# Hybrid block step: conv mLSTM, gated spatial branch, output projection, gated FFN

A Trainium2 kernel in Tile, and a series of changes to it. Each change is traced through the code, then its result is given.

The kernel runs one block over 1024 prompt tokens and 32 sample tokens: a norm, input projections, a causal convolution with an mLSTM of four heads, a gated spatial branch, an output projection and a gated feed-forward. Weights arrive by `SP.dma_start` into `wp` tiles, are split into F32R high and low parts, and are multiplied against split operands into PSUM tiles `acc`, which per-job `evac` functions empty. `run_all` walks the job list with loads and splits issued ahead, while generators such as `mlstm` wait in the `fill` queue and advance one step per `tick`. Wide activations live in 34 slots of tag `s`, small tiles in pool `mp`, and intermediates such as `b_d` and `sig_d` pass through DRAM. The framework derives the semaphores from the order in which the code reads and writes each tile, and a slot is reused once its earlier tile's accesses are done.

## The inputs

The reference program's inputs, by name, type and shape:

~~~text
x_prompt: float32 [1, 1024, 1024]
x_sample: float32 [8, 4, 1024]
state_conv: float32 [1, 8, 3, 2048]
state_C: float32 [1, 8, 4, 256, 256]
state_n: float32 [1, 8, 4, 256]
state_m: float32 [1, 8, 4]
g_norm1: float32 [1, 1024]
w_in: float32 [1, 1024, 8200]
b_i: float32 [1, 4]
b_f: float32 [1, 4]
ln_g: float32 [1, 1024]
ln_b: float32 [1, 1024]
w_s: float32 [1, 4, 128, 128]
b_s: float32 [1, 4, 128]
conv_w: float32 [1, 4, 2048]
conv_b: float32 [1, 2048]
hn_g: float32 [1, 1024]
b_gate: float32 [1, 2, 1024]
w_proj_a: float32 [1, 1024, 1024]
w_proj_b: float32 [1, 1024, 1024]
w_out: float32 [1, 1024, 1024]
g_norm2: float32 [1, 1024]
w_ffn_in: float32 [1, 1024, 5632]
w_ffn_out: float32 [1, 2816, 1024]
g_final: float32 [1024]
~~~

## The kernel

This version passes the check below. Parts that the changes do not touch are left out, as marked.

~~~python
from collections import deque
from contextlib import ExitStack, nullcontext
import concourse.bass as bass
import concourse.tile as tile
from concourse import mybir
from concourse._compat import with_exitstack
from concourse.masks import make_identity
F32 = mybir.dt.float32
F32R = mybir.dt.float32r
AF = mybir.ActivationFunctionType
ALU = mybir.AluOpType
P = 128
D = 1024
TP = 1024
TS = 32
T = TP + TS
KT = D // P
H = 4
DH = 256
CW = 352
NB = 8
LT = 4
DFF = 2816
NF = DFF // P
EPS = 1e-6
NEG = -3.0e38
NWARM = 20
NCST = 4
REDO = (6, 7)
SLOTS = 34
SLOT_W = 1088
COL = dict(u=0, vg=8, q=16, k=24, v=32, o=40, ga=48, gb=56)
# ... lines 33 to 41 left out
):
    nc = tc.nc
    PE, V, A, G, SP = nc.tensor, nc.vector, nc.scalar, nc.gpsimd, nc.sync
    sp = ctx.enter_context(tc.tile_pool(name="slots", bufs=SLOTS))
    wp = ctx.enter_context(tc.tile_pool(name="wp", bufs=2))
    cp = ctx.enter_context(tc.tile_pool(name="cp", bufs=1))
    mp = ctx.enter_context(tc.tile_pool(name="mp", bufs=2))
    pa = ctx.enter_context(tc.tile_pool(name="pa", bufs=2, space=bass.MemoryType.PSUM))
    pm = ctx.enter_context(tc.tile_pool(name="pm", bufs=2, space=bass.MemoryType.PSUM))
    dp = ctx.enter_context(tc.tile_pool(name="dp", bufs=1, space=bass.MemoryType.DRAM))
    def S(name, dt=F32):
        return sp.tile([P, SLOT_W], dt, tag="s", name=name)
    def bank(name):
        return pm.tile([P, 512], F32, tag="sm", name=name)
    def f(ap):
        return ap.bitcast(F32)
    sig_d = [dp.tile([KT, P, T], F32, name=f"sig{i}_d") for i in range(2)]
    a_d = dp.tile([KT, P, T], F32, name="a_d")
    b_d = dp.tile([KT, P, T], F32, name="b_d")
    pm_d = dp.tile([KT, P, T], F32, name="pm_d")
    nm_d = dp.tile([36, P], F32, name="nm_d")
    wi_d = dp.tile([36, P], F32, name="wi_d")
    dec_d = dp.tile([64], F32, name="dec_d")
    qs_d = dp.tile([H, TS, DH], F32, name="qs_d")
    rs_d = dp.tile([9, P], F32, name="rs_d")
    idn = cp.tile([P, P], F32, name="idn")
    vec = cp.tile([P, 40], F32, name="vec")
    vall = cp.tile([P, 472], F32, name="vall")
    gbias, cvw, scT = vall[:, 0:8].unsqueeze(1), vall[:, 8:88], vall[:, 88:472]
    r01 = cp.tile([P, 2], F32, name="r01")
    gat = cp.tile([P, 9, 8], F32, name="gat")
    cols = cp.tile([P, 4, 36], F32, name="cols")
    decB = cp.tile([P, 64], F32, name="decB")
    decS = cp.tile([NB, H], F32, name="decS")
    maskneg = cp.tile([P, P], F32, name="maskneg")
    masks_s = cp.tile([TS, TS], F32, name="masks_s")
    bsel = cp.tile([TS, TS], F32, name="bsel")
    bm4 = cp.tile([P, NB], F32, name="bm4")
    ncol = cp.tile([P, 8], F32, name="ncol")
    wsS = cp.tile([TS, 4, TS], F32, name="wsS")
    ones = cp.tile([P, 1], F32, name="ones")
    def g1c(k): return vec[:, k:k + 1]
    def g2c(k): return vec[:, 8 + k:9 + k]
    def hnc(k): return vec[:, 16 + k:17 + k]
    def bgc(i, k): return vec[:, 24 + 8 * i + k:25 + 8 * i + k]
    fill = deque()
    def tick(n=1):
        for _ in range(n):
            if not fill:
                return
            try:
                next(fill[0])
            except StopIteration:
                fill.popleft()
    def drain():
        while fill:
            tick()
    def mm(out, l, r, start, stop):
        PE.matmul(out, l, r, start=start, stop=stop)
    def tr(out, in_):
        n = in_.shape[0]
        p0 = in_.start_partition if hasattr(in_, "start_partition") else 0
        PE.transpose(out, in_, idn[:n, :n])
    def rstd_cols(ss, n, name, scale=1.0 / D):
        w = ss.shape[1]
        v = mp.tile([P, 9], F32, tag="rs_v", name=name + "_v")
        V.tensor_scalar(v[:n, :w], ss, scale, EPS, op0=ALU.mult, op1=ALU.add)
        return rsqrt_cols(v[:n, :w], n, w, name)
    def rsqrt_cols(v, n, w, name):
        s = mp.tile([P, 9], F32, tag="rs_s", name=name + "_s")
        A.activation(s[:n, :w], v, AF.Sqrt)
        r = mp.tile([P, 9], F32, tag="rs_r", name=name + "_r")
        V.reciprocal(r[:n, :w], s[:n, :w])
        t = mp.tile([P, 9], F32, tag="rs_t", name=name + "_t")
        V.scalar_tensor_tensor(t[:n, :w], r[:n, :w], -0.5, r[:n, :w], op0=ALU.mult, op1=ALU.mult)
        V.tensor_tensor(t[:n, :w], t[:n, :w], v, op=ALU.mult)
        V.scalar_tensor_tensor(r[:n, :w], t[:n, :w], 1.5, r[:n, :w], op0=ALU.add, op1=ALU.mult)
        return r
    class Job:
        parts = ()
    class TJob(Job):
        def __init__(self, src, kt, opnd, evac, ticks=1):
            self.kt, self.opnd, self.evac, self.ticks = kt, opnd, evac, ticks
            self.hook = None
            self.parts = [(src, self)]
        def prep(self, i, raw):
            kt = self.kt
            self.wh = wp.tile([P, KT, P], F32R, tag="wh", name="wh")
            self.wl = wp.tile([P, KT, P], F32R, tag="wl", name="wl")
            A.activation(self.wh[:, :kt], raw[:, :kt], AF.Copy)
            V.tensor_tensor(self.wl[:, :kt], raw[:, :kt], f(self.wh[:, :kt]), op=ALU.subtract)
        def run(self):
            acc = pa.tile([P, 3, 512], F32, tag="acc", name="acc")
# ... lines 135 to 159 left out
    def fold(o, n):
        r = mp.tile([TS, 264], F32, tag="fold", bufs=1, name="fold")
        A.activation(r[:, :n], o[TS:2 * TS, :n], AF.Copy)
        V.tensor_tensor(r[:, :n], o[:TS, :n], r[:, :n], op=ALU.add)
        return r
    class AJob(Job):
        def __init__(self, col, opnd, evac, gates=False, ticks=1, after=None, pre=None, pool=False):
            self.opnd, self.evac, self.gates, self.ticks = opnd, evac, gates, ticks
            self.after, self.pre = after, pre
            self.n = 264 if gates else 256
            self.parts = [(w_in[col + i], self) for i in range(2)]
            self.hi = self.lo = None
            self.pool = pool
        def alloc(self):
            self.hi = [S("avh", F32R)[:, :1056].rearrange("p (k n) -> p k n", n=264) for _ in range(2)]
            self.lo = [S("avl", F32R)[:, :1056].rearrange("p (k n) -> p k n", n=264) for _ in range(2)]
        def prep(self, i, raw):
            if self.hi is None:
                self.alloc()
# ... lines 179 to 192 left out
        def run(self):
            n = self.n
            for g in range(3):
                acc = pa.tile([P, 3, 512], F32, tag="acc", name="acc_a")
# ... lines 197 to 208 left out
    class VStart(Job):
        def __init__(self):
            self.qs = [AJob(COL["v"] + 2 * q, hT, None, gates=(q == 1), pool=False) for q in range(2)]
            self.parts = [p for q in self.qs for p in q.parts]
            self.pre = None
        def prep(self, i, raw):
            self.qs[i // 2].prep(i % 2, raw)
        def run(self):
            vs = [new_v(h) for h in range(2)]
            accs = {}
            for t, q in [(t, q) for t in range(9) for q in range(2)]:
# ... lines 220 to 222 left out
                if q == 0:
                    accs[t] = pa.tile([P, 3, 512], F32, tag="acc", name="acc_v")
# ... lines 225 to 244 left out
    def add(job):
        jobs.append(job)
        for i, (src, j) in enumerate(job.parts):
            parts.append((src, job, i))
        job_end.append(len(parts))
    def load_to(n):
        while state["loaded"] < min(n, len(parts)):
            i = state["loaded"]
            src, job, _ = parts[i]
            raw = wp.tile([P, KT, P], F32, tag="wh" if i == 3 else "raw", bufs=2 if i == 3 else 3, name="raw")
            SP.dma_start(raw[:, :src.shape[1]], src)
            raws[i] = raw
            state["loaded"] += 1
    def prep_to(n):
        while state["prepped"] < min(n, len(parts)):
            i = state["prepped"]
            load_to(i + 1)
            _, job, j = parts[i]
            job.prep(j, raws.pop(i))
            state["prepped"] += 1
            load_to(min(i + 4, state["cap"]))
    def run_all(upto=None):
        upto = len(jobs) if upto is None else upto
        while state["run"] < upto:
            i = state["run"]
            n = i + 1
            while n < len(jobs) - 1 and not jobs[n].parts:
                n += 1
            prep_to(job_end[min(n, len(jobs) - 1) if i else 0])
            jobs[i].run()
            state["run"] += 1
    hT = [(S(f"hh{k}", F32R), S(f"hl{k}", F32R)) for k in range(KT)]
    def setup_consts():
        V.memset(ones, 1.0)
        warm = mp.tile([P, 1], F32, tag="ss", name="warm")
        A.activation(warm, ones, AF.Sqrt)
        make_identity(nc, idn)
        A.dma_start(vall, vecs)
        V.memset(gat, 0.0)
# ... lines 284 to 304 left out
    def load_x(t):
        n = P if t < 8 else TS
        xt[t] = wp.tile([P, D], F32, tag="wl", name=f"x{t}")
        SP.dma_start(xt[t][:n], x_nat[P * t:P * t + n])
    def load_xc(t):
        n = P if t < 8 else TS
        xc[t] = S(f"xc{t}")
        SP.dma_start(xc[t][:, :KT * n], x_tok[:, KT * P * t:KT * P * t + KT * n])
    def norm_x(grp):
        w = len(grp)
        cols_n = sum(P if t < 8 else TS for t in grp)
        ss = mp.tile([P, 2], F32, tag="ss", name="ss")
        if grp[-1] == 8:
            V.memset(ss, 1.0)
        for i, t in enumerate(grp):
            n = P if t < 8 else TS
            sq = mp.tile([P, D], mybir.dt.bfloat16, tag="cst", bufs=NCST, name="sq")
            with tc.issue_after(anchor[-1]) if anchor else nullcontext():
                A.activation(sq[:n], xt.pop(t)[:n], AF.Square, accum_out=ss[:n, i:i + 1])
        return rstd_cols(ss[:, :w], P, f"n1_{grp[0]}")
    def spread(grp, r):
        rb = bank("rb_ps")
        for i, t in enumerate(grp):
            n = P if t < 8 else TS
            rw = mp.tile([P, P], F32, tag="sT", name="rw")
            V.tensor_copy(rw[:n], r[:n, i:i + 1].to_broadcast([n, P]))
            mm(rb[:, P * i:P * i + n], rw[:n], idn[:n, :n], True, True)
        return rb
    def raw_split(t, k):
        hi, lo = (a[:, P * t:P * (t + 1)] for a in hT[k])
        x = xc[t][:, P * k:P * (k + 1)]
        A.activation(hi, x, AF.Copy, scale=g1c(k))
        V.scalar_tensor_tensor(lo, x, g1c(k), f(hi), op0=ALU.mult, op1=ALU.subtract)
    def split_x(grp, rb, k0, k1):
        c0 = P * grp[0]
        for k in range(k0, k1):
            hi, lo = hT[k]
            for i, t in enumerate(grp):
                n = P if t < 8 else TS
                x = xc[t][:, n * k:n * (k + 1)]
                V.scalar_tensor_tensor(x, x, g1c(k), rb[:, P * i:P * i + n], op0=ALU.mult, op1=ALU.mult)
                a = A.activation(hi[:, c0 + P * i:c0 + P * i + n], x, AF.Copy).ins
                if t > 1:
                    anchor.append(a)
                V.tensor_tensor(lo[:, c0 + P * i:c0 + P * i + n], x, f(hi[:, c0 + P * i:c0 + P * i + n]),
                                op=ALU.subtract)
                if t == 8:
                    G.tensor_copy(hi[:, T:T + TS], f(lo[:, TP:T]))
    vtiles = {}
    def new_v(h):
        vs = [S(f"v{h}_{g}")[:, :774].rearrange("p (j n) -> p j n", n=258) for g in range(3)]
        for g in range(3):
            G.memset(vs[g][:, :, 256:258], 1.0)
        vtiles[h] = vs
        return vs
    def v_evac(h):
        def ev(g, acc):
            vs = vtiles[h] if h in vtiles else new_v(h)
            n = 2 if g == 2 else 3
            A.activation(vs[g][:, 0:n, 0:256], acc[:, 0:n, 0:256], AF.Copy)
            if g == 2:
                G.tensor_copy(vs[g][:TS, 2, 0:256], fold(acc[:, 2], 256)[:, 0:256])
        return ev
    def conv_evac(kind, h, dt, dst):
        ct = 8 * kind + 2 * h + dt
        def ev(acc):
            raw = S("raw_qk")
            rs = raw[:, 1027:1083].rearrange("p (b s) -> p b s", s=7)
            G.memset(raw[:, 0:3], 0.0)
            G.tensor_copy(rs[:, :, 0:3],
                          scT[:, 24 * ct:24 * (ct + 1)].rearrange("p (b r) -> p b r", r=3))
            A.activation(raw[:, 3:707].rearrange("p (a c) -> p a c", c=CW), acc[:, 0:2, :CW], AF.Copy)
            A.activation(raw[:, 707:1027], acc[:, 2, 0:320], AF.Copy)
            A.activation(rs[:, :, 3:7], acc[:, 2, 320:352].rearrange("p (b t) -> p b t", t=LT), AF.Copy)
            c = S("qk")
            cs = c[:, TP:T].rearrange("p (b t) -> p b t", t=LT)
            def w(j):
                return cvw[:, 16 * j + ct:16 * j + ct + 1]
            A.activation(c[:, 0:704].rearrange("p (a c) -> p a c", c=CW), acc[:, 0:2, :CW], AF.Identity,
                         scale=w(3), bias=w(4))
            A.activation(c[:, 704:T], acc[:, 2, :CW], AF.Identity, scale=w(3), bias=w(4))
            for j in range(3):
                V.scalar_tensor_tensor(c[:, :TP], raw[:, j:j + TP], w(j), c[:, :TP],
                                       op0=ALU.mult, op1=ALU.add)
                V.scalar_tensor_tensor(cs, rs[:, :, j:j + 4], w(j), cs, op0=ALU.mult, op1=ALU.add)
            co = mp.tile([P, 27], F32, tag="co", name="co")
            G.tensor_copy(co[:, 0:3], raw[:, 1024:1027])
            G.tensor_copy(co[:, 3:27].rearrange("p (b r) -> p b r", r=3), rs[:, :, 4:7])
            A.activation(c[:, :T], c[:, :T], AF.Silu)
            dst[dt] = c
            SP.dma_start(conv_out[ct], co)
        return ev
    def o_evac(dst, dt):
        def ev(acc):
            so = S("so")
            A.activation(so[:, :T].rearrange("p (a c) -> p a c", c=CW), acc[:, :, :CW], AF.Sigmoid)
            dst[dt] = so
        return ev
    def sig_evac(i, k):
        def ev(acc):
            s = S("sig")
            A.activation(s[:, :T].rearrange("p (a c) -> p a c", c=CW), acc[:, :, :CW], AF.Sigmoid,
                         bias=bgc(i, k))
            SP.dma_start(sig_d[i][k], s[:, :T])
        return ev
    def gates():
        bc = [P, 9, 4]
        W = 36
        gs = S("gates")
        def v3(t):
            return t.rearrange("p (j h) -> p j h", h=4)
# ... lines 416 to 437 left out
        def row(R, i):
            return R[:, i * P:(i + 1) * P]
# ... lines 440 to 454 left out
        ab = mp.tile([1, 64], F32, tag="ab", bufs=1, name="ab")
        mrow = mp.tile([1, W], F32, tag="mrow", bufs=1, name="mrow")
# ... lines 457 to 470 left out
        stm = mp.tile([W, NB, 1], F32, tag="stm", bufs=1, name="stm")
        SP.dma_start(stm[32:W, :, 0], state_m)
        def grp(r):
            return r[32:W, 0:TS].rearrange("p (b t) -> p b t", t=LT)
# ... lines 475 to 482 left out
        V.tensor_tensor(t2[:W], Min[:W], M[:W], op=ALU.subtract)
        V.tensor_scalar(nM[:W], M[:W], -1.0, None, op0=ALU.mult)
        V.tensor_tensor(dcy[:W], Min[:W], ML[:W], op=ALU.subtract)
        A.activation(wi[:W], t2[:W], AF.Exp)
        A.activation(dcy[:W], dcy[:W], AF.Exp)
        SP.dma_start(nm_d, nM[:W])
        SP.dma_start(wi_d, wi[:W])
        SP.dma_start(dec_d[0:32].unsqueeze(1), dcy[:32, 0:1], allow_slow_non_contiguous=True)
        SP.dma_start(dec_d[32:64].rearrange("(h b) -> h b", b=NB), grp(dcy)[:, :, 0],
                     allow_slow_non_contiguous=True)
        SP.dma_start(decB, dec_d.unsqueeze(0).to_broadcast([P, 64]))
        SP.dma_start(decS, dec_d[32:64].rearrange("(h b) -> b h", b=NB), allow_slow_non_contiguous=True)
        yield
        yield
        ps = bank("gc_ps")
        for i, r in enumerate((g_, t0, t1, t2)):
            tr(ps[:, W * i:W * (i + 1)], r[:W])
        c2 = cols.rearrange("p a n -> p (a n)")
        V.tensor_copy(c2[:, 0:W], ps[:, 0:W])
        A.activation(c2[:, W:2 * W], ps[:, W:2 * W], AF.Exp)
        V.tensor_scalar(c2[:, W:2 * W], c2[:, W:2 * W], 0.0625, None, op0=ALU.mult)
        A.activation(c2[:, 2 * W:3 * W], ps[:, 2 * W:3 * W], AF.Exp, scale=-1.0)
        A.activation(c2[:, 3 * W:4 * W], ps[:, 3 * W:4 * W], AF.Exp)
        yield
    def colv(i, j, h, n=P):
        return cols[:n, i, 4 * j + h:4 * j + h + 1]
    def mlstm(h, q, k, so):
        E, wb = S("E"), S("wb")
        vs = vtiles.pop(h)
        def vt(j):
            return vs[j // 3][:, j % 3]
        for dst, src in ((E, nm_d), (wb, wi_d)):
            SP.dma_start(dst[:, :TP].rearrange("p (j t) -> p j t", t=P),
                         src[0:32].rearrange("(j h) t -> h j t", h=H)[h:h + 1].to_broadcast([P, 8, P]))
            SP.dma_start(dst[:, TP:T], src[32 + h:33 + h, 0:TS].to_broadcast([P, TS]))
        cst = {}
        def load_c(b):
            c = mp.tile([P, 2, DH], F32, tag="cst", bufs=NCST, name="cst")
            SP.dma_start(c, state_C[0, b, h].rearrange("(v p) d -> p v d", p=P))
            cst[b] = c
        E3 = E[:, :TP].rearrange("p (j t) -> p j t", t=P)
        V.tensor_tensor(E3, E3, maskneg.unsqueeze(1).to_broadcast([P, 8, P]), op=ALU.add)
        V.tensor_tensor(E[:TS, TP:T], E[:TS, TP:T], masks_s, op=ALU.add)
        for j in range(8):
            A.activation(E3[:, j], E3[:, j], AF.Exp, bias=colv(0, j, h))
        A.activation(E[:TS, TP:T], E[:TS, TP:T], AF.Exp, bias=colv(0, 8, h, TS))
        yield
        qk = {}
        Cx = [None, None, None]
        kts, vsp = {}, []
        def kt_part(g, n):
            if n == 0:
                kts[g] = S("kt")[:, :D].rearrange("p (j a c) -> p j a c", a=2, c=P)
            for i in range(8 * n, 8 * n + 8):
                dt, a, b = i // 16, i // 4 % 4, i % 4
                x = k[dt][32 * a:32 * a + 32, 512 * g:512 * (g + 1)].rearrange("p (j t) -> p j t", t=P)
                V.transpose(out=kts[g][32 * b:32 * b + 32, :, dt, 32 * a:32 * a + 32],
                            in_=x[:, :, 32 * b:32 * b + 32])
        def split(hi, lo, x, eng=V):
            A.activation(hi, x, AF.Copy)
            eng.tensor_tensor(lo, x, f(hi), op=ALU.subtract)
        def mm3(o, l, r, start, stop):
            mm(o, l[0], r[0], start, False)
            mm(o, l[0], r[1], False, False)
            mm(o, l[1], r[0], False, stop)
        def s1(j):
            js = slice(P * j, P * (j + 1))
            if j == 0:
                for n in range(4):
                    kt_part(0, n)
            if j < 4:
                kt_part(1, j)
            b = bank("s_ps")
            for dt in range(2):
                mm(b[:, 0:P], k[dt][:, js], q[dt][:, js], dt == 0, dt == 1)
            sT = mp.tile([P, 2, P], F32R, tag="sT", name="sT")
            V.scalar_tensor_tensor(E3[:, j], b[:, 0:P], 0.0625, E3[:, j], op0=ALU.mult, op1=ALU.mult)
            split(sT[:, 0], sT[:, 1], E3[:, j])
            kt = kts[j // 4][:, j % 4].rearrange("p a c -> p (a c)")
            kw = mp.tile([P, 2, DH], F32R, tag="cst", bufs=NCST, name="kw")
            A.activation(kw[:, 0], kt, AF.Copy, scale=colv(1, j, h))
            V.scalar_tensor_tensor(kw[:, 1], kt, colv(1, j, h), f(kw[:, 0]), op0=ALU.mult, op1=ALU.subtract)
            if j == 0:
                vsp.append(S("vsp", F32R)[:, :1032].rearrange("p (b i n) -> p b i n", b=2, n=258))
            v2 = [vsp[0][:, j % 2, i] for i in range(2)]
            split(*v2, vt(j)[:, 0:258])
            qw = None
            if j > 0:
                qw = mp.tile([P, 2, 2 * P], F32R, tag="cst", bufs=NCST, name="qw")
                for dt in range(2):
                    G.tensor_tensor(q[dt][:, js], q[dt][:, js], wb[:, js], op=ALU.mult)
                    split(*(qw[:, i, P * dt:P * (dt + 1)] for i in range(2)), q[dt][:, js], G)
            qk[j] = (sT, kw, qw, v2)
        def s2(j):
            sT, kw, qw, vp = qk.pop(j)
            C0 = Cx[0]
            C1 = mp.tile([P, 2, 258], F32, tag="Cx", name="Cx")
            us = []
            for dt in range(2):
                u = bank("u_ps")
                mm3(u[:, 0:258], [kw[:, i, P * dt:P * (dt + 1)] for i in range(2)], vp, True, True)
                if C0 is None:
                    V.tensor_copy(C1[:, dt], u[:, 0:258])
                else:
                    V.scalar_tensor_tensor(C1[:, dt], C0[:, dt], decB[:, 4 * j + h:4 * j + h + 1],
                                           u[:, 0:258], op0=ALU.mult, op1=ALU.add)
            Cx[1] = C1
            return sT, qw, vp
        def s3(j, sT, qw, vp):
            C0 = Cx[0]
            n = bank("n_ps")
            mm3(n[:, 0:258], [sT[:, i] for i in range(2)], vp, True, C0 is None)
            if C0 is not None:
                for dt in range(2):
                    mm3(n[:, 0:258], [qw[:, i, P * dt:P * (dt + 1)] for i in range(2)],
                        [Cx[2][:, i, dt] for i in range(2)], False, dt == 1)
            A.activation(vt(j)[:, 0:258], n[:, 0:258], AF.Copy)
            Cx[0] = Cx[1]
            if j < 7:
                Cx[2] = mp.tile([P, 2, 2, 258], F32R, tag="Cs", bufs=1, name="Cs")
                A.activation(Cx[2][:, 0], Cx[0], AF.Copy)
                V.tensor_tensor(Cx[2][:, 1], Cx[0], f(Cx[2][:, 0]), op=ALU.subtract)
        s1(0)
        yield
        for j in range(8):
            if j < 7:
                s1(j + 1)
                yield
            sq = s2(j)
            yield
            s3(j, *sq)
            yield
        for b in range(3):
            load_c(b)
        for dt in range(2):
            SP.dma_start(C_prompt[h, dt], Cx[0][:, dt, 0:256])
        G.tensor_copy(ncol[:, 2 * h:2 * h + 2], Cx[0][:, :, 256])
        yield
        b = bank("st_ps")
        for dt in range(2):
            tr(b[:TS, P * dt:P * (dt + 1)], q[dt][:, TP:T])
            tr(b[:TS, DH + P * dt:DH + P * (dt + 1)], k[dt][:, TP:T])
        qS = mp.tile([TS, DH], F32, tag="qw", name="qS")
        kS = mp.tile([TS, DH], F32, tag="qw", name="kS")
        A.activation(qS, b[:TS, 0:DH], AF.Copy)
        V.tensor_scalar(kS, b[:TS, DH:2 * DH], colv(1, 8, h, TS), None, op0=ALU.mult)
        SP.dma_start(qs_d[h], qS)
        qb = {}
        def load_q(bb):
            t = S("qb")
            SP.dma_start(t[:, :LT * DH].rearrange("p (t d) -> p t d", d=DH),
                         qs_d[h, LT * bb:LT * (bb + 1)].unsqueeze(0).to_broadcast([P, LT, DH]))
            qb[bb] = t
        load_q(0)
        nS = mp.tile([TS, DH], F32, tag="Cx", name="nS")
        SP.dma_start(nS, state_nr[h])
        K4 = mp.tile([P, DH], F32R, tag="K4", bufs=1, name="K4")
        V4 = mp.tile([P, DH], F32R, tag="V4", bufs=1, name="V4")
        A.activation(K4[0:32], kS, AF.Copy)
        A.activation(K4[32:64], kS, AF.Copy)
        V.tensor_tensor(K4[64:96], kS, f(K4[0:32]), op=ALU.subtract)
        V.tensor_tensor(K4[96:128], kS, f(K4[0:32]), op=ALU.subtract)
        v8 = vt(8)[:TS, 0:DH]
        A.activation(V4[0:32], v8, AF.Copy)
        A.activation(V4[64:96], v8, AF.Copy)
        V.tensor_tensor(V4[32:64], v8, f(V4[0:32]), op=ALU.subtract)
        V.tensor_tensor(V4[96:128], v8, f(V4[0:32]), op=ALU.subtract)
        yield
        b = bank("ss_ps")
        for dt in range(2):
            mm(b[:TS, 0:TS], k[dt][:, TP:T], q[dt][:, TP:T], dt == 0, dt == 1)
        mm(b[:TS, 128:128 + DH], bsel, kS, True, True)
        sS = mp.tile([TS, TS], F32, tag="sS", bufs=1, name="sS")
        V.scalar_tensor_tensor(sS, b[:TS, 0:TS], 0.0625, E[:TS, TP:T], op0=ALU.mult, op1=ALU.mult)
        nn = mp.tile([NB, DH], F32, tag="Cx", name="nn")
        SP.dma_start(nn, state_n[0, :, h])
        V.scalar_tensor_tensor(nn, nn, decS[:, h:h + 1], b[:NB, 128:128 + DH], op0=ALU.mult, op1=ALU.add)
        SP.dma_start(n_sample[0, :, h], nn)
        junk = mp.tile([P, DH], F32, tag="junk", bufs=1, name="junk")
        denI = mp.tile([TS, 1], F32, tag="denI", bufs=1, name="denI")
        V.tensor_tensor_reduce(junk[:TS], qS, nS, 1.0, 0.0, ALU.mult, ALU.add, denI)
        V.tensor_tensor(denI, denI, colv(3, 8, h, TS), op=ALU.mult)
        yield
        numI = mp.tile([P, 2, TS], F32, tag="numI", bufs=1, name="numI")
        for bb in range(NB):
            if bb + 1 < NB:
                load_q(bb + 1)
            km = mp.tile([P, DH], F32R, tag="kw", name="km")
            G.tensor_scalar(km, f(K4), bm4[:, bb:bb + 1], None, op0=ALU.mult)
            c = cst.pop(bb)
            qq = qb.pop(bb)
            for t in range(LT):
                for v in range(2):
                    V.tensor_tensor_reduce(junk, c[:, v], qq[:, DH * t:DH * (t + 1)], 1.0, 0.0,
                                           ALU.mult, ALU.add, numI[:, v, LT * bb + t:LT * bb + t + 1])
                yield
            b = bank("cu_ps")
            for v in range(2):
                mm(b[:, DH * v:DH * (v + 1)], V4[:, P * v:P * (v + 1)], km, True, True)
            c2 = c.rearrange("p v d -> p (v d)")
            dc = 32 + NB * h + bb
            V.scalar_tensor_tensor(c2, c2, decB[:, dc:dc + 1], b, op0=ALU.mult, op1=ALU.add)
            SP.dma_start(C_sample[0, bb, h].rearrange("(v p) d -> p v d", p=P), c)
            if bb + 3 < NB:
                load_c(bb + 3)
        yield
        V.tensor_tensor(numI, numI, wb[:, TP:T].unsqueeze(1).to_broadcast([P, 2, TS]), op=ALU.mult)
        yield
        b = bank("sn_ps")
# ... lines 692 to 700 left out
        den = mp.tile([P, 9], F32, tag="den", bufs=1, name="den")
        dv = mp.tile([P, 9], F32, tag="dv", bufs=1, name="dv")
        st = mp.tile([P, 9, 6], F32, tag="st", bufs=1, name="st")
        mv = mp.tile([P, 9, 2], F32, tag="mv", bufs=1, name="mv")
# ... lines 705 to 713 left out
        for j in range(9):
            n = P if j < 8 else TS
            V.bn_stats(st[:n, j], vt(j)[:n, 0:256])
            V.bn_aggr(mv[:n, j], st[:n, j])
        yield
        V.tensor_tensor(dv, den, den, op=ALU.mult)
        V.tensor_tensor(dv, dv, mv[:, :, 1], op=ALU.mult)
        V.tensor_scalar(dv, dv, EPS, None, op0=ALU.add)
        r = rsqrt_cols(dv, P, 9, "hn")
        V.tensor_tensor(den, den, r, op=ALU.mult)
        for j in range(9):
            n = P if j < 8 else TS
            V.tensor_scalar(vt(j)[:n, 0:256], vt(j)[:n, 0:256], mv[:n, j, 0:1], den[:n, j:j + 1],
                            op0=ALU.subtract, op1=ALU.mult)
        yield
        for dt in range(2):
            for g in range(3):
                b = bank("hT_ps")
                js = range(4 * g, min(4 * g + 4, 9))
                w = 0
                for j in js:
                    n = P if j < 8 else TS
                    tr(b[:, w:w + n], vt(j)[:n, P * dt:P * (dt + 1)])
                    w += n
                o = so[dt][:, 512 * g:512 * g + w]
                V.scalar_tensor_tensor(o, b[:, :w], hnc(2 * h + dt), o, op0=ALU.mult, op1=ALU.mult)
                yield
            SP.dma_start(b_d[2 * h + dt], so[dt][:, :T])
    vn = {}
    vst = cp.tile([P, 9, 4, 6], F32, name="vst")
    def vg_evac(qr):
        def ev(g, acc):
            for j in range(3):
                t = 3 * g + j
                n = P if t < 8 else TS
                if qr == 0:
                    vn[t] = S(f"vn{t}")
                o = vn[t][:n, DH * qr:DH * (qr + 1)]
                A.activation(o, fold(acc[:, j], DH)[:, 0:DH] if t == 8 else acc[:n, j, 0:DH], AF.Gelu)
                V.bn_stats(vst[:n, t, qr], o)
        return ev
    gm = {}
    def ln_setup():
        gm["g"], gm["b"] = S("ln_g"), S("ln_b")
        SP.dma_start(gm["g"][:, :D], ln_g.to_broadcast([P, D]))
        SP.dma_start(gm["b"][:, :D], ln_b.to_broadcast([P, D]))
    def ln_all():
        ln_setup()
        mv = mp.tile([P, 9, 2], F32, tag="mv", bufs=1, name="lmv")
# ... lines 763 to 766 left out
        dv = mp.tile([P, 9], F32, tag="dv", bufs=1, name="ldv")
# ... lines 768 to 814 left out
    def u_evac(ct):
        def ev(acc):
            u = S("u")
            A.activation(u[:, :T].rearrange("p (a c) -> p a c", c=CW), acc[:, :, :CW], AF.Gelu)
            us.append((ct, u))
            if ct > 0:
                fill.append(spatial(*us.pop(0)))
            if ct == KT - 1:
                fill.append(spatial(*us.pop(0)))
        return ev
    def load_opnd(dram, dst, k):
        r, hi = S("or", F32R), S("oh", F32R)
        SP.dma_start(f(r[:, :T]), dram[k])
        A.activation(hi[:, :T], f(r[:, :T]), AF.Copy)
        V.tensor_tensor(r[:, :T], f(r[:, :T]), f(hi[:, :T]), op=ALU.subtract)
        dst[k] = (hi, r)
    def a3(t):
        return t[:, :T].rearrange("p (a c) -> p a c", c=CW)
    b_op, a_op, m_op, h2_op = {}, {}, {}, {}
    x2 = {}
    def load_sig(i, k, store):
        s = S("sigl")
        SP.dma_start(s[:, :T], sig_d[i][k])
        store[k] = s
    sgs = [{}, {}]
    pms = {}
    def pb_evac(k):
        def ev(acc):
            s = sgs[1].pop(k)
            V.tensor_tensor(a3(s), acc[:, :, :CW], a3(s), op=ALU.mult)
            SP.dma_start(pm_d[k], s[:, :T])
        return ev
    def load_pm(k):
        t = S("pml")
        SP.dma_start(t[:, :T], pm_d[k])
        pms[k] = t
    def pa_evac(k):
        def ev(acc):
            s, p = sgs[0].pop(k), pms.pop(k)
            V.tensor_tensor(a3(s), acc[:, :, :CW], a3(s), op=ALU.mult)
            G.tensor_tensor(s[:, :T], s[:, :T], p[:, :T], op=ALU.add)
            hi, lo = S("mh", F32R), S("ml", F32R)
            A.activation(hi[:, :T], s[:, :T], AF.Copy)
            V.tensor_tensor(lo[:, :T], s[:, :T], f(hi[:, :T]), op=ALU.subtract)
            m_op[k] = (hi, lo)
        return ev
    def load_xT(k):
        x2[k] = S("xT")
        SP.dma_start(x2[k][:, :T], x_chan[k])
    sqa = {}
    def wo_evac(k):
        def ev(acc):
            x = x2[k]
            V.tensor_tensor(a3(x), acc[:, :, :CW], a3(x), op=ALU.add)
            if k == 0:
                sqa["a"] = S("sqa")
                G.tensor_tensor(sqa["a"][:, :T], x[:, :T], x[:, :T], op=ALU.mult)
            else:
                sq = S("sq")
                A.activation(sq[:, :T], x[:, :T], AF.Square)
                G.tensor_tensor(sqa["a"][:, :T], sqa["a"][:, :T], sq[:, :T], op=ALU.add)
        return ev
    def make_h2(k):
        hi, lo = S("h2h", F32R), S("h2l", F32R)
        A.activation(hi[:, :T], x2[k][:, :T], AF.Copy, scale=g2c(k))
        V.scalar_tensor_tensor(lo[:, :T], x2[k][:, :T], g2c(k), f(hi[:, :T]),
                               op0=ALU.mult, op1=ALU.subtract)
        h2_op[k] = (hi, lo)
    rB = {}
    def rms2():
        for _ in range(4):
            yield
        b = bank("r2_ps")
        a = sqa.pop("a")
        ss = mp.tile([P, 9], F32, tag="ss9", bufs=1, name="ss9")
        V.memset(ss, 1.0)
        for t in range(9):
            n = P if t < 8 else TS
            mm(b[:n, t:t + 1], a[:, P * t:P * t + n], ones, True, True)
        V.tensor_copy(ss[:, 0:8], b[:, 0:8])
        V.tensor_copy(ss[:TS, 8:9], b[:TS, 8:9])
        r = rstd_cols(ss, P, "r2")
        yield
        yield
        b = bank("r2t_ps")
        tr(b[:9, :P], r)
        rr = mp.tile([9, P], F32, tag="sT", name="rr")
        V.tensor_copy(rr, b[:9, :P])
        SP.dma_start(rs_d, rr)
        rB["r"] = S("rB")
        SP.dma_start(rB["r"][:, :T], rs_d.rearrange("j t -> (j t)").unsqueeze(0)[:, :T].to_broadcast([P, T]))
# ... lines 906 to 908 left out
    def g_evac(i):
        def ev(acc):
            tg = S("tg")
            V.tensor_tensor(a3(tg), acc[:, :, :CW], a3(rB["r"]), op=ALU.mult)
            A.activation(tg[:, :T], tg[:, :T], AF.Silu)
            tgs[i] = tg
        return ev
    def u2_evac(i):
        def ev(acc):
            tg = tgs.pop(i)
            tu = S("tu")
            V.tensor_tensor(a3(tu), acc[:, :, :CW], a3(rB["r"]), op=ALU.mult)
            G.tensor_tensor(tu[:, :T], tu[:, :T], tg[:, :T], op=ALU.mult)
            hi, lo = S("ah", F32R), S("al", F32R)
            A.activation(hi[:, :T], tu[:, :T], AF.Copy)
            V.tensor_tensor(lo[:, :T], tu[:, :T], f(hi[:, :T]), op=ALU.subtract)
            act[i] = (hi, lo)
        return ev
    def f2_evac(j):
        def ev(acc):
            V.tensor_tensor(a3(x2[j]), acc[:, :, :CW], a3(x2[j]), op=ALU.add)
        return ev
    class FinalJob(Job):
        def __init__(self, fs):
            self.fs = fs
            self.parts = [(w_ffn_last[i], self) for i in range(len(fs))]
            self.w = []
        def prep(self, i, raw):
            wh, wl = (S(n, F32R)[:, :D].rearrange("p (k m) -> p k m", m=P) for n in ("fwh", "fwl"))
            A.activation(wh, raw, AF.Copy)
            V.tensor_tensor(wl, raw, f(wh), op=ALU.subtract)
            self.w.append((wh, wl))
        def group(self, o, j, cs, ks):
            for i in ks:
                wh, wl = self.w[i]
                hi, lo = act[self.fs[i]]
                mm(o, wh[:, j], hi[:, cs], i == 0, False)
                mm(o, wh[:, j], lo[:, cs], False, False)
                mm(o, wl[:, j], hi[:, cs], False, i == len(self.fs) - 1)
        def evac(self, o, j, cs, w):
            if j % 2:
                V.tensor_tensor(x2[j][:, cs], o, x2[j][:, cs], op=ALU.add)
            else:
                t = S("fe")
                A.activation(t[:, :w], o, AF.Copy)
                G.tensor_tensor(x2[j][:, cs], t[:, :w], x2[j][:, cs], op=ALU.add)
        def run(self):
# ... lines 956 to 959 left out
            for c0, w in ((0, 384), (384, 384), (768, 288)):
                cs = slice(c0, c0 + w)
                js = list(range(KT))
                if c0 == 0:
                    os = {}
                    for j in range(6):
                        if j % 3 == 0:
                            acc = pa.tile([P, 3, 512], F32, tag="acc", name="acc_f")
# ... lines 968 to 984 left out
        def out(self, t):
            n = P if t < 8 else TS
            y = S("y")
            ss = mp.tile([P, 1], F32, tag="fss", name="fss")
            if t == 8:
                bs = [bank("f_ps") for _ in range(2)]
                s2 = mp.tile([P, 2], F32, tag="ss", name="fs2")
# ... lines 992 to 1003 left out
            b = pa.tile([P, 3, 512], F32, tag="acc", name="f_ps")
            for j in range(KT):
                tr(b[:n, j // 4, P * (j % 4):P * (j % 4 + 1)], x2[j][:, P * t:P * t + n])
            y2 = y[:n, :D].rearrange("p (a c) -> p a c", c=512)
            A.activation(y2, b[:n, 0:2], AF.Square, accum_out=ss[:n])
# ... lines 1009 to 1013 left out
    def wcol(c, k):
        return w_in[COL[c] + k]
    A.dma_start(vec, gvecs)
    graw = mp.tile([P, KT, 8], F32, tag="Cx", name="graw")
    A.dma_start(graw, w_gate)
    v0 = VStart()
    add(v0)
# ... lines 1021 to 1026 left out
        def __init__(self, fn):
            self.fn = fn
        def run(self):
            self.fn()
# ... lines 1031 to 1060 left out
    def early_b(k0, k1):
        for k in range(k0, k1):
            load_opnd(b_d, b_op, k)
    last_u.hook = lambda k: early_b(k, k + 1)
    for k in range(KT):
        def st(k=k):
            if k == 0:
                load_sig(1, 0, sgs[1])
            if k + 1 < KT:
                load_sig(1, k + 1, sgs[1])
# ... lines 1071 to 1078 left out
        def st(k=k):
            if k == 0:
                load_sig(0, 0, sgs[0])
                load_pm(0)
            if k + 1 < KT:
                load_sig(0, k + 1, sgs[0])
                load_pm(k + 1)
# ... lines 1086 to 1091 left out
        def st(k=k):
            if k + 1 < KT:
                load_xT(k + 1)
# ... lines 1095 to 1101 left out
    def pair(i):
        add(TJob(w_ffn_in[i], KT, h2_op, g_evac(i)))
        add(TJob(w_ffn_in[NF + i], KT, h2_op, u2_evac(i)))
    class ActView:
        def __init__(self, blk):
            self.blk = blk
        def __getitem__(self, k):
            return act[self.blk[k]]
    def ffn2(blk):
        for j in range(KT):
            add(TJob(w_ffn_out[blk[0] // 3, j], len(blk), ActView(blk), f2_evac(j)))
        add(Start(lambda: [act.pop(i) for i in blk]))
# ... lines 1114 to 1121 left out
    add(FinalJob(blocks[-1]))
    start = tc.manual_schedule(engines={mybir.EngineType.Activation, mybir.EngineType.DVE})
    start.__enter__()
    load_to(1)
# ... lines 1126 to 1129 left out
    load_xc(2)
    load_x(0)
    setup_consts()
    wz = mp.tile([P, 512], mybir.dt.bfloat16, tag="cst", bufs=NCST, name="wz")
    V.memset(wz, 0.0)
    wps = bank("warm_ps")
    for _ in range(NWARM):
        mm(wps, wz[:, :P], wz, True, True)
    for k in range(KT):
        raw_split(0, k)
# ... lines 1140 to 1146 left out
    load_x(1)
    start.__exit__(None, None, None)
    last = [i for i in nc.cur_bb.bb.instructions if i.engine == mybir.EngineType.Activation][-1]
    def norm01():
        yield
        V.tensor_copy(r01[:, 1:2], norm_x([1])[:, 0:1])
        load_x(3)
        yield
        setup_masks()
    def redo(t):
        rb = spread([t], r01[:, t:t + 1])
        for k in range(0, 8, 2):
            split_x([t], rb, k, k + 2)
            yield
    def feed(t):
        r = r2 if t == 2 else norm_x([t])
        if t + 1 < 9:
            if t + 1 not in xt:
                load_x(t + 1)
            load_xc(t + 1)
        yield
        rb = spread([t], r)
        for k in range(0, 8, 2):
            split_x([t], rb, k, k + 2)
            yield
# ... lines 1172 to 1193 left out
_OUTS = [("y_prompt", (TP, D)), ("y_sample", (TS, D)), ("conv_out", (16, P, 27)), ("C_prompt", (H, 2, P, DH)),
# ... lines 1195 to 1198 left out
    def tiles(w):
        k, m = w.shape
        return w.reshape(k // P, P, m // P, P).transpose(2, 1, 0, 3)
    def chans(v):
        return v.reshape(-1, v.shape[-1] // P, P).transpose(2, 0, 1).reshape(P, -1)
# ... lines 1204 to 1224 left out
def _results(r):
    import numpy as np
    cv = r["conv_out"].reshape(2 * D, 27).T
    return (r["y_prompt"].reshape(1, TP, D), r["y_sample"].reshape(NB, LT, D),
            np.ascontiguousarray(cv[:3]).reshape(1, 1, 3, 2 * D),
            np.ascontiguousarray(r["C_prompt"].reshape(H, DH, DH).transpose(0, 2, 1)).reshape(1, 1, H, DH, DH),
            np.ascontiguousarray(r["n_prompt"].T).reshape(1, 1, H, DH), r["m_prompt"].reshape(1, 1, H),
            np.ascontiguousarray(cv[3:]).reshape(1, NB, 3, 2 * D), r["C_sample"], r["n_sample"],
            np.ascontiguousarray(r["m_sample"].T).reshape(1, NB, H), r["gm_v_sample"].reshape(1, NB, LT, D))
def kernel(**inputs):
# ... lines 1235 to 1240 left out
    for name, a in _arrange({k: _np.asarray(v) for k, v in inputs.items()}).items():
        arrays[f"in_{name}_dram"] = a
        args.append(nc.dram_tensor(f"in_{name}_dram", a.shape, mybir.dt.from_np(a.dtype), kind="ExternalInput").ap())
    for name, shape in _OUTS:
        args.append(nc.dram_tensor(f"out_{name}_dram", shape, F32, kind="ExternalOutput").ap())
# ... lines 1246 to 1250 left out
~~~

## The check

Each version is built for the chip and then run in the instruction-level simulator with its race detector on. The run must end, and the outputs must be finite and agree with the reference within bounds. A version can fail by a data race (a PSUM bank conflict among them), a semaphore race, a deadlock, NaN or inf, wrong values, a read of memory that it has not written, or a refusal by the build. The simulator fills memory that was never written with NaN and refuses most reads of bytes that still belong to an earlier tile. Tile gives a tile its slot at its first write; tiles of one tag take their slots in the order in which the code first writes them, while other ready work may be reordered; a deadlock over slots is found when the kernel is built.

## Change 1, to the kernel above

~~~diff
--- before.py
+++ after.py
@@ -25,7 +25,6 @@
 EPS = 1e-6
 NEG = -3.0e38
 NWARM = 20
-NCST = 4
 REDO = (6, 7)
 SLOTS = 34
 SLOT_W = 1088
@@ -318,7 +317,7 @@
             V.memset(ss, 1.0)
         for i, t in enumerate(grp):
             n = P if t < 8 else TS
-            sq = mp.tile([P, D], mybir.dt.bfloat16, tag="cst", bufs=NCST, name="sq")
+            sq = mp.tile([P, D], mybir.dt.bfloat16, tag="cst", bufs=3, name="sq")
             with tc.issue_after(anchor[-1]) if anchor else nullcontext():
                 A.activation(sq[:n], xt.pop(t)[:n], AF.Square, accum_out=ss[:n, i:i + 1])
         return rstd_cols(ss[:, :w], P, f"n1_{grp[0]}")
@@ -517,7 +516,7 @@
             SP.dma_start(dst[:, TP:T], src[32 + h:33 + h, 0:TS].to_broadcast([P, TS]))
         cst = {}
         def load_c(b):
-            c = mp.tile([P, 2, DH], F32, tag="cst", bufs=NCST, name="cst")
+            c = mp.tile([P, 2, DH], F32, tag="cst", bufs=3, name="cst")
             SP.dma_start(c, state_C[0, b, h].rearrange("(v p) d -> p v d", p=P))
             cst[b] = c
         E3 = E[:, :TP].rearrange("p (j t) -> p j t", t=P)
@@ -528,8 +527,8 @@
         A.activation(E[:TS, TP:T], E[:TS, TP:T], AF.Exp, bias=colv(0, 8, h, TS))
         yield
         qk = {}
-        Cx = [None, None, None]
-        kts, vsp = {}, []
+        Cx = [None, None]
+        kts = {}
         def kt_part(g, n):
             if n == 0:
                 kts[g] = S("kt")[:, :D].rearrange("p (j a c) -> p j a c", a=2, c=P)
@@ -538,13 +537,6 @@
                 x = k[dt][32 * a:32 * a + 32, 512 * g:512 * (g + 1)].rearrange("p (j t) -> p j t", t=P)
                 V.transpose(out=kts[g][32 * b:32 * b + 32, :, dt, 32 * a:32 * a + 32],
                             in_=x[:, :, 32 * b:32 * b + 32])
-        def split(hi, lo, x, eng=V):
-            A.activation(hi, x, AF.Copy)
-            eng.tensor_tensor(lo, x, f(hi), op=ALU.subtract)
-        def mm3(o, l, r, start, stop):
-            mm(o, l[0], r[0], start, False)
-            mm(o, l[0], r[1], False, False)
-            mm(o, l[1], r[0], False, stop)
         def s1(j):
             js = slice(P * j, P * (j + 1))
             if j == 0:
@@ -555,53 +547,40 @@
             b = bank("s_ps")
             for dt in range(2):
                 mm(b[:, 0:P], k[dt][:, js], q[dt][:, js], dt == 0, dt == 1)
-            sT = mp.tile([P, 2, P], F32R, tag="sT", name="sT")
-            V.scalar_tensor_tensor(E3[:, j], b[:, 0:P], 0.0625, E3[:, j], op0=ALU.mult, op1=ALU.mult)
-            split(sT[:, 0], sT[:, 1], E3[:, j])
-            kt = kts[j // 4][:, j % 4].rearrange("p a c -> p (a c)")
-            kw = mp.tile([P, 2, DH], F32R, tag="cst", bufs=NCST, name="kw")
-            A.activation(kw[:, 0], kt, AF.Copy, scale=colv(1, j, h))
-            V.scalar_tensor_tensor(kw[:, 1], kt, colv(1, j, h), f(kw[:, 0]), op0=ALU.mult, op1=ALU.subtract)
-            if j == 0:
-                vsp.append(S("vsp", F32R)[:, :1032].rearrange("p (b i n) -> p b i n", b=2, n=258))
-            v2 = [vsp[0][:, j % 2, i] for i in range(2)]
-            split(*v2, vt(j)[:, 0:258])
+            sT = mp.tile([P, P], F32, tag="sT", name="sT")
+            V.scalar_tensor_tensor(sT, b[:, 0:P], 0.0625, E3[:, j], op0=ALU.mult, op1=ALU.mult)
+            kw = mp.tile([P, DH], F32, tag="kw", name="kw")
+            A.activation(kw, kts[j // 4][:, j % 4].rearrange("p a c -> p (a c)"), AF.Copy, scale=colv(1, j, h))
             qw = None
             if j > 0:
-                qw = mp.tile([P, 2, 2 * P], F32R, tag="cst", bufs=NCST, name="qw")
+                qw = mp.tile([P, 2, P], F32, tag="qw", name="qw")
                 for dt in range(2):
-                    G.tensor_tensor(q[dt][:, js], q[dt][:, js], wb[:, js], op=ALU.mult)
-                    split(*(qw[:, i, P * dt:P * (dt + 1)] for i in range(2)), q[dt][:, js], G)
-            qk[j] = (sT, kw, qw, v2)
+                    G.tensor_tensor(qw[:, dt], q[dt][:, js], wb[:, js], op=ALU.mult)
+            qk[j] = (sT, kw, qw)
         def s2(j):
-            sT, kw, qw, vp = qk.pop(j)
+            sT, kw, qw = qk.pop(j)
             C0 = Cx[0]
-            C1 = mp.tile([P, 2, 258], F32, tag="Cx", name="Cx")
+            C1 = mp.tile([P, 2, 257], F32, tag="Cx", name="Cx")
             us = []
             for dt in range(2):
                 u = bank("u_ps")
-                mm3(u[:, 0:258], [kw[:, i, P * dt:P * (dt + 1)] for i in range(2)], vp, True, True)
+                mm(u[:, 0:257], kw[:, P * dt:P * (dt + 1)], vt(j)[:, 0:257], True, True)
                 if C0 is None:
-                    V.tensor_copy(C1[:, dt], u[:, 0:258])
+                    V.tensor_copy(C1[:, dt], u[:, 0:257])
                 else:
                     V.scalar_tensor_tensor(C1[:, dt], C0[:, dt], decB[:, 4 * j + h:4 * j + h + 1],
-                                           u[:, 0:258], op0=ALU.mult, op1=ALU.add)
+                                           u[:, 0:257], op0=ALU.mult, op1=ALU.add)
             Cx[1] = C1
-            return sT, qw, vp
-        def s3(j, sT, qw, vp):
+            return sT, qw
+        def s3(j, sT, qw):
             C0 = Cx[0]
             n = bank("n_ps")
-            mm3(n[:, 0:258], [sT[:, i] for i in range(2)], vp, True, C0 is None)
+            mm(n[:, 0:257], sT, vt(j)[:, 0:257], True, C0 is None)
             if C0 is not None:
                 for dt in range(2):
-                    mm3(n[:, 0:258], [qw[:, i, P * dt:P * (dt + 1)] for i in range(2)],
-                        [Cx[2][:, i, dt] for i in range(2)], False, dt == 1)
-            A.activation(vt(j)[:, 0:258], n[:, 0:258], AF.Copy)
+                    mm(n[:, 0:257], qw[:, dt], C0[:, dt], False, dt == 1)
+            A.activation(vt(j)[:, 0:257], n[:, 0:257], AF.Copy)
             Cx[0] = Cx[1]
-            if j < 7:
-                Cx[2] = mp.tile([P, 2, 2, 258], F32R, tag="Cs", bufs=1, name="Cs")
-                A.activation(Cx[2][:, 0], Cx[0], AF.Copy)
-                V.tensor_tensor(Cx[2][:, 1], Cx[0], f(Cx[2][:, 0]), op=ALU.subtract)
         s1(0)
         yield
         for j in range(8):
@@ -1014,7 +993,7 @@
     def wcol(c, k):
         return w_in[COL[c] + k]
     A.dma_start(vec, gvecs)
-    graw = mp.tile([P, KT, 8], F32, tag="Cx", name="graw")
+    graw = mp.tile([P, KT, 8], F32, tag="graw", bufs=1, name="graw")
     A.dma_start(graw, w_gate)
     v0 = VStart()
     add(v0)
@@ -1130,7 +1109,7 @@
     load_xc(2)
     load_x(0)
     setup_consts()
-    wz = mp.tile([P, 512], mybir.dt.bfloat16, tag="cst", bufs=NCST, name="wz")
+    wz = mp.tile([P, 512], mybir.dt.bfloat16, tag="cst", bufs=3, name="wz")
     V.memset(wz, 0.0)
     wps = bank("warm_ps")
     for _ in range(NWARM):
~~~

The change replaces the split F32R matmuls of `s2` and `s3` with single F32 matmuls on 257 columns, cuts the `cst` tag to three slots, and gives `graw` its own tag. Two things are to be checked: whether the two slots each of `sT`, `kw`, `qw` and `Cx` hold what `s3(j)` still reads when `s1(j + 1)` writes, and whether three `cst` slots cover the `load_c` prefetch.

The loop issues `s1(j + 1)`, `s2(j)`, `s3(j)` in that order. `mp` has `bufs=2`, so while `s1(j + 1)` writes, `sT`, `kw` and `qw` hold at most the tiles of j and j + 1. A third tile of any of them comes with `s1(j + 2)`, after `s2(j)` has issued the last read of `kw` and `s3(j)` the last reads of `sT` and `qw`. `s2(j)` puts `C1` beside `C0`; the next `C1` follows `s3(j)`, the last reader of `C0`. Every wait is on earlier code. `vt(j)[:, 0:257]` lies inside the 256 values plus the memset columns, and 257 fp32 fit a 512-column bank.

The three calls `load_c(0)` to `load_c(2)` take three `cst` slots. Trip `bb` reads `c`, updates it in place, issues the `C_sample` store, and only then calls `load_c(bb + 3)`. Tiles bb, bb + 1 and bb + 2 are the most alive at once, and the new load waits only for a store already issued. The requests for `sq`, `cst` and `wz` all state `bufs=3`, so the tag is consistent.

Verdict: it passes the check.

Result: the version passed the check.

## Change 2, on top of change 1

~~~diff
--- before.py
+++ after.py
@@ -389,7 +389,10 @@
             co = mp.tile([P, 27], F32, tag="co", name="co")
             G.tensor_copy(co[:, 0:3], raw[:, 1024:1027])
             G.tensor_copy(co[:, 3:27].rearrange("p (b r) -> p b r", r=3), rs[:, :, 4:7])
-            A.activation(c[:, :T], c[:, :T], AF.Silu)
+            sg = S("sg")
+            A.activation(sg[:, :T], c[:, :T], AF.Sigmoid)
+            V.scalar_tensor_tensor(c[:, :T], c[:, :T], 1.0 if kind == 0 else 0.0625, sg[:, :T],
+                                   op0=ALU.mult, op1=ALU.mult)
             dst[dt] = c
             SP.dma_start(conv_out[ct], co)
         return ev
@@ -499,7 +502,6 @@
         c2 = cols.rearrange("p a n -> p (a n)")
         V.tensor_copy(c2[:, 0:W], ps[:, 0:W])
         A.activation(c2[:, W:2 * W], ps[:, W:2 * W], AF.Exp)
-        V.tensor_scalar(c2[:, W:2 * W], c2[:, W:2 * W], 0.0625, None, op0=ALU.mult)
         A.activation(c2[:, 2 * W:3 * W], ps[:, 2 * W:3 * W], AF.Exp, scale=-1.0)
         A.activation(c2[:, 3 * W:4 * W], ps[:, 3 * W:4 * W], AF.Exp)
         yield
@@ -548,7 +550,7 @@
             for dt in range(2):
                 mm(b[:, 0:P], k[dt][:, js], q[dt][:, js], dt == 0, dt == 1)
             sT = mp.tile([P, P], F32, tag="sT", name="sT")
-            V.scalar_tensor_tensor(sT, b[:, 0:P], 0.0625, E3[:, j], op0=ALU.mult, op1=ALU.mult)
+            V.tensor_tensor(sT, b[:, 0:P], E3[:, j], op=ALU.mult)
             kw = mp.tile([P, DH], F32, tag="kw", name="kw")
             A.activation(kw, kts[j // 4][:, j % 4].rearrange("p a c -> p (a c)"), AF.Copy, scale=colv(1, j, h))
             qw = None
@@ -601,8 +603,8 @@
         for dt in range(2):
             tr(b[:TS, P * dt:P * (dt + 1)], q[dt][:, TP:T])
             tr(b[:TS, DH + P * dt:DH + P * (dt + 1)], k[dt][:, TP:T])
-        qS = mp.tile([TS, DH], F32, tag="qw", name="qS")
-        kS = mp.tile([TS, DH], F32, tag="qw", name="kS")
+        qS = mp.tile([TS, DH], F32, tag="qS", bufs=1, name="qS")
+        kS = mp.tile([TS, DH], F32, tag="kS", bufs=1, name="kS")
         A.activation(qS, b[:TS, 0:DH], AF.Copy)
         V.tensor_scalar(kS, b[:TS, DH:2 * DH], colv(1, 8, h, TS), None, op0=ALU.mult)
         SP.dma_start(qs_d[h], qS)
@@ -613,7 +615,7 @@
                          qs_d[h, LT * bb:LT * (bb + 1)].unsqueeze(0).to_broadcast([P, LT, DH]))
             qb[bb] = t
         load_q(0)
-        nS = mp.tile([TS, DH], F32, tag="Cx", name="nS")
+        nS = mp.tile([TS, DH], F32, tag="nS", bufs=1, name="nS")
         SP.dma_start(nS, state_nr[h])
         K4 = mp.tile([P, DH], F32R, tag="K4", bufs=1, name="K4")
         V4 = mp.tile([P, DH], F32R, tag="V4", bufs=1, name="V4")
@@ -632,8 +634,8 @@
             mm(b[:TS, 0:TS], k[dt][:, TP:T], q[dt][:, TP:T], dt == 0, dt == 1)
         mm(b[:TS, 128:128 + DH], bsel, kS, True, True)
         sS = mp.tile([TS, TS], F32, tag="sS", bufs=1, name="sS")
-        V.scalar_tensor_tensor(sS, b[:TS, 0:TS], 0.0625, E[:TS, TP:T], op0=ALU.mult, op1=ALU.mult)
-        nn = mp.tile([NB, DH], F32, tag="Cx", name="nn")
+        V.tensor_tensor(sS, b[:TS, 0:TS], E[:TS, TP:T], op=ALU.mult)
+        nn = mp.tile([NB, DH], F32, tag="nn", bufs=1, name="nn")
         SP.dma_start(nn, state_n[0, :, h])
         V.scalar_tensor_tensor(nn, nn, decS[:, h:h + 1], b[:NB, 128:128 + DH], op0=ALU.mult, op1=ALU.add)
         SP.dma_start(n_sample[0, :, h], nn)
@@ -646,7 +648,7 @@
         for bb in range(NB):
             if bb + 1 < NB:
                 load_q(bb + 1)
-            km = mp.tile([P, DH], F32R, tag="kw", name="km")
+            km = mp.tile([P, DH], F32R, tag="km", name="km")
             G.tensor_scalar(km, f(K4), bm4[:, bb:bb + 1], None, op0=ALU.mult)
             c = cst.pop(bb)
             qq = qb.pop(bb)
@@ -877,7 +879,7 @@
         yield
         b = bank("r2t_ps")
         tr(b[:9, :P], r)
-        rr = mp.tile([9, P], F32, tag="sT", name="rr")
+        rr = mp.tile([9, P], F32, tag="cv", name="rr")
         V.tensor_copy(rr, b[:9, :P])
         SP.dma_start(rs_d, rr)
         rB["r"] = S("rB")
~~~

The change builds SiLU from a Sigmoid and a multiply, moves the 0.0625 factor into that multiply for `kind` 1, and gives several small tiles other tags. Two things are to be checked: whether every product that uses `k` carries 0.0625 exactly once, and whether the extra `sg` tile can always get one of the 34 slots without a wait cycle.

`conv_evac` now leaves in `c` the value x times sigmoid(x), times 0.0625 for `kind` 1, so the keys carry the factor and the queries carry 1.0. Row 1 of `cols` is the bare `Exp`, `sT` is `b[:, 0:P]` times `E3[:, j]`, and `sS` is the score times `E`. Scores get the factor from `k[dt]`; `kw` gets it through `kts`, and `C1` through `kw`; `kS` gets it through the transpose, and with it `K4`, `km` and the `bsel` product. Each of these products holds it once. As a power of two, it moves without rounding.

`raw`, `c` and `sg` are first written in that order. Before the Sigmoid writes `sg`, the code has issued every reader of `raw`: the taps on VectorE and the two copies into `co`. None of them needs `sg`, so `raw` gives its slot back, and `c` with `sg` occupies two slots as `c` with `raw` did. The only reader of `sg` is the multiply behind it, which needs just `c` and `sg`. That slot returns without any later tile, so no circle of waits can form. The retagged `qS`, `kS`, `nS`, `nn` and `km` get their slots written again only after the readers of the earlier tile were issued.

Verdict: it passes the check.

Result: the version passed the check.

## Change 3, to the kernel above

~~~diff
--- before.py
+++ after.py
@@ -350,11 +350,13 @@
                                 op=ALU.subtract)
                 if t == 8:
                     G.tensor_copy(hi[:, T:T + TS], f(lo[:, TP:T]))
-    vtiles = {}
+    vtiles, vhi = {}, {}
     def new_v(h):
-        vs = [S(f"v{h}_{g}")[:, :774].rearrange("p (j n) -> p j n", n=258) for g in range(3)]
+        raw = [S(f"v{h}_{g}") for g in range(3)]
+        vs = [r[:, :774].rearrange("p (j n) -> p j n", n=258) for r in raw]
+        vhi[h] = [r[:, 776:1033].bitcast(F32R) for r in raw]
         for g in range(3):
-            G.memset(vs[g][:, :, 256:258], 1.0)
+            G.memset(vs[g][:, :, 256:257], 1.0)
         vtiles[h] = vs
         return vs
     def v_evac(h):
~~~

The change adds F32R views `vhi` over columns 776 to 1032 of the V slots and narrows the memset in `new_v` to column 256. Two things are to be checked: whether the `vhi` views stay inside the slot and clear of the 774 columns of `vs`, and whether every column of `vt(j)` that `s1` reads has been written.

`SLOT_W` is 1088. `vs` takes columns 0 to 773 of each slot, three blocks of 258. `raw[:, 776:1033]` is 257 columns that start two columns behind `vs` and end 55 short of the slot, and F32R has the width of F32. The `vhi` views are in bounds and disjoint from `vs`.

A head's values fill `DH` = 256 columns of a block; `v_evac` writes `0:256`. The memset used to write columns 256 and 257 and now writes `256:257`, which is column 256 alone. Of 258 columns, 257 are covered. `s1` still calls `split(*v2, vt(j)[:, 0:258])`, whose `A.activation(hi, x, AF.Copy)` reads column 257 as well. The first such read is `s1(0)` of head 0, where `vt(0)` is block 0 of the tile named `v0_0`: one fp32 per partition there was never written, and the read is refused.

On a chip the stray column would feed only column 257 of the tiles that follow, such as `u`, `n` and `Cx`, while `C_prompt`, `ncol` and `bn_stats` take columns 0 to 256; the broken rule is the simulator's.

Verdict: it reads memory that it has not written, or goes out of bounds.

Result: the version read memory that it had not written, or went out of bounds.

~~~text
RuntimeError: Attempt to read data for sbuf tensor v0_0_264 (id: 71) accessed memory that's partially uninitialized
~~~
